# A change to a kernel

A Trainium2 kernel in raw Bass. Each change is traced through the code before it is run; then its result is given, and at the end why.

## The inputs

From the reference program:

~~~python
D_MODEL = 1024
BATCH = 1
SEQ = 256
DEPTH = 1
MEM_LEN = 256
POOL_WINDOWS = (2, 4, 8, 16)
POOL_GROUPS = 4
POOL_GROUP_DIM = D_MODEL // 8
POOL_DIM = POOL_GROUPS * POOL_GROUP_DIM
MLA_HEADS = 8
QK_NOPE_DIM = 128
QK_ROPE_DIM = 64
V_HEAD_DIM = 128
Q_LORA_RANK = 384
KV_LORA_RANK = 256
MLA_V_DIM = MLA_HEADS * V_HEAD_DIM
ROPE_THETA = 10000.0
Q_BLOCK = 128
XATTN_HEADS = 4
XATTN_HEAD_DIM = 128
XATTN_DIM = XATTN_HEADS * XATTN_HEAD_DIM
N_BRANCHES = 3
IN_SPLIT_SIZES = (POOL_DIM, Q_LORA_RANK, KV_LORA_RANK, QK_ROPE_DIM, XATTN_DIM, N_BRANCHES * D_MODEL)
D_IN = sum(IN_SPLIT_SIZES)
N_GROUPS = 4
EXPERTS_PER_GROUP = 8
N_EXPERTS = N_GROUPS * EXPERTS_PER_GROUP
TOP_K = 2
D_EXPERT = D_MODEL // 4
MOE_BLOCK = 128
RMS_EPS = 1e-6
NEG_INF = -1e30
N_HEADS = 16
HEAD_DIM = D_MODEL // N_HEADS
N_MIXERS = 2
CHUNK = 64
LEFT_CHUNKS = 8
BAND = (LEFT_CHUNKS + 1) * CHUNK
REL_CLIP = 128
N_REL = (CHUNK - 1) + REL_CLIP + 1
N_A_LAYERS = (DEPTH + N_MIXERS - 1) // N_MIXERS
def setup_inputs(seed=0):
    out = dict(first_inputs(seed))
    for name, value in second_inputs(seed + 1).items():
        if name != "x":
            out[name + "_2"] = value
    return out
def setup_inputs(seed=0):
    import zlib
    import numpy as np
    out = dict(_drawn_inputs(seed))
    spreads = {}
    factors = {'gate_b': 3.337,
     'mem_norm_g': 2.777,
     'b_router_group': 8.0,
     'b_router_expert': 2.71,
     'g_post_mix_2': 3.501,
     'g_pre_ffn_2': 3.595,
     'g_post_ffn_2': 4.84}
    for name, (base, spread) in spreads.items():
        noise = np.random.default_rng([zlib.crc32(name.encode()), seed]).standard_normal(out[name].shape)
        drawn = base * np.exp(spread * noise) if base else spread * noise
        out[name] = __import__('jax').numpy.asarray(drawn.astype(out[name].dtype))
    for name, factor in factors.items():
        out[name] = (out[name] * factor).astype(out[name].dtype)
    return out
~~~

## The kernel

This version passes the check below. Parts that the changes do not touch are left out, as marked.

~~~python
from contextlib import ExitStack
import numpy as np
import concourse.bass as bass
from concourse import mybir
F = mybir.dt.float32
FR = mybir.dt.float32r
I32 = mybir.dt.int32
ALU = mybir.AluOpType
ACT = mybir.ActivationFunctionType
AX = mybir.AxisListType.X
P = 128
RAW = 6
# ... lines 13 to 17 left out
EPS = 1e-6
# ... lines 19 to 24 left out
G_MIX, G_MEM, G_Q, G_KV, G_POOL, G_MIX2, G_FFN2, G_END = np.cumsum([0, 8, 8, 3, 2, 4, 8, 8]).tolist()
# ... lines 26 to 44 left out
class Queue:
    def __init__(self, sem, chained):
        self.sem, self.chained, self.items, self.n = sem, chained, [], 0
    def tok(self):
        return (self.sem, self.n)
    def __call__(self, fn, *waits, inc=1, free=False):
        waits = [w for w in waits if w is not None]
        if self.chained and not free and self.n:
            waits.append(self.tok())
        self.items.append((fn, waits, inc))
        self.n += inc
        return self.tok()
    def emit(self, eng):
        seen = {}
        for fn, waits, inc in self.items:
            need = {}
            for sem, val in waits:
                key = id(sem)
                if val > seen.get(key, 0) and val > need.get(key, (None, 0))[1]:
                    need[key] = (sem, val)
            for key, (sem, val) in need.items():
# ... lines 66 to 68 left out
            if inc:
                ins.then_inc(self.sem, inc)
class Banks:
    def __init__(self, tensors):
        self.t, self.free, self.order = tensors, [None] * len(tensors), list(range(len(tensors)))
# ... lines 74 to 76 left out
    def give(self, b, tok):
        self.free[b] = tok
        self.order.append(b)
def build(nc, x, mem, positions, w_in, gate_b, w_uq, w_uk, w_uv, pool_w, w_mem_kv, w_br_pool, w_br_mla,
          w_br_mem, w_out, w_gate_e, w_up_e, w_down_e, w_qkv, w_o, w_gate, w_up, w_down,
          gvec, grow, w_route, b_route, rel_ext, cst, cst_pool, out, force_general=False):
    ctx = ExitStack()
    with ctx:
        def sb(name, shape, dt=F):
            return ctx.enter_context(nc.sbuf_tensor(name, shape, dt))
# ... lines 87 to 93 left out
        def sp(fn, *waits):
            sp_items.append((fn, [w for w in waits if w is not None]))
        banks = Banks([ctx.enter_context(nc.psum_tensor(f"ps{i}", [P, 512], F)) for i in range(8)])
        def ps(b):
            return banks.t[b]
        raw = sb("raw", [P, RAW, 2048])
        with ExitStack() as rounded:
            wh, wl, fra, frb = (rounded.enter_context(nc.sbuf_tensor(n, s, FR)) for n, s in (
                ("wh", [P, PIECES, 1024]), ("wl", [P, PIECES, 1024]), ("fra", [P, 8192]), ("frb", [P, 4096])))
        ext = sb("ext", [P, EXT, 2048])
        hTh, hTl = (fra[:, a:a + 2048].rearrange("p (t n) -> p t n", t=8) for a in (0, 2048))
        mTh, mTl = (fra[:, a:a + 2048].rearrange("p (t n) -> p t n", t=8) for a in (4096, 6144))
        ymh, yml = (frb[:, a:a + 1024].rearrange("p (t n) -> p t n", t=4) for a in (0, 1024))
        yph, ypl = (frb[:, a:a + 1024].rearrange("p (t n) -> p t n", t=4) for a in (2048, 3072))
        X = sb("X", [P, 2, 1024])
        H = sb("H", [P, 2, 1024])
        junk = sb("junk", [P, 1024])
        C = sb("C", [P, C_END])
# ... lines 112 to 118 stand in the diff
        posi = sb("posi", [P, 2], I32)
        gb = sb("gb", [P, 2, 1024])
        rt = sb("rt", [P, 640])
        flag = sb("flag", [P, 1], I32)
        ident = C[:, C_ID:C_ID + P]
        def load(dst, src, *waits):
# ... lines 125 to 131 stand in the diff
        raw_count, raw_tok, slot_of = [0] * (RAW + EXT), {}, {}
        free_slots = [(i, None) for i in range(RAW)]
        units, pieces = [], []
        at = {"unit": 0, "piece": 0, "loaded": 0, "split": 0, "late": None, "late_sp": None, "experts": None}
        def unit(key, src, shape, split):
            units.append((key, src, shape, split))
            if split:
                per = max(1, 1024 // shape[1])
                for a in range(0, shape[0], per):
                    pieces.append((len(units) - 1, a, min(per, shape[0] - a)))
# ... lines 142 to 146 left out
        def issue():
            while at["loaded"] < len(units):
# ... lines 149 to 154 left out
                src = units[u][1]
                if u == at["late"]:
                    at["late_sp"] = len(sp_items)
                if len(src.shape) == 4:
                    parts = [(raw_view(u)[:, a, :].rearrange("p (b c) -> p b c", b=src.shape[2]), src[:, a])
                             for a in range(src.shape[1])]
                else:
                    parts = [(raw_view(u), src)]
                for dst, part in parts:
                    sp(lambda e, dst=dst, part=part, z=z: e.dma_start(dst, part).then_inc(s_raw[z], 16), tok)
# ... lines 165 to 211 left out
        def k8(w, c0, c1, key, split=True):
# ... lines 213 to 248 left out
        for c in (0, 2, 4, 1, 3, 5):
            k8(w_qkv[0], 512 * c, 512 * c + 512, ("qkv", c))
# ... lines 251 to 254 left out
        for c in range(12):
            if c < 11:
                for key, w in (("fg", w_gate), ("fu", w_up)):
                    unit((key, c), w[0].rearrange("(k p) n -> p k n", p=P)[:, :, 256 * c:256 * c + 256], (8, 256), True)
            if c:
# ... lines 260 to 266 stand in the diff
            for n, (a, b) in enumerate(pairs):
                last = n == len(pairs) - 1
                t = pe(lambda e, a=a, b=b, n=n, last=last: e.matmul(
# ... lines 270 to 276 stand in the diff
            if bs is None:
                bs = [banks.take() for _ in range(2)]
                first += [banks.free[b] for b in bs]
# ... lines 280 to 285 stand in the diff
                        for n, (a, w) in enumerate(((ah, h), (al, h), (ah, l))):
                            s0, s1 = k0 + kk == 0 and n == 0, k0 + kk == total - 1 and n == 2
                            end = s1 or (kk == k - 1 and i == 1 and n == 2)
                            tok = pe(lambda e, o=ps(bs[i])[:, 0:cols], a=a[:, k0 + kk, sl], w=w[:, kk, :],
                                     s0=s0, s1=s1: e.matmul(o, a, w, start=s0, stop=s1),
                                     t, *first, inc=1 if end else 0)
                            first = []
                done_piece(q, tok)
# ... lines 294 to 306 stand in the diff
                        for n, (a, w) in enumerate(((ah, h), (al, h), (ah, l))):
                            s0, s1 = k0 + kk == 0 and n == 0, k0 + kk == nk - 1 and n == 2
                            end = s1 or (kk == k - 1 and j == m - 1 and n == 2)
                            tok = pe(lambda e, o=ps(bs[j])[:, 0:256], a=a[:, k0 + kk, :], w=w[:, kk, sl],
                                     s0=s0, s1=s1: e.matmul(o, w, a, start=s0, stop=s1),
                                     t, *first, inc=1 if end else 0)
                            first = []
                done_piece(q, tok)
                k0 += k
                yield
            return bs, tok
        def whole(steps):
            while True:
                try:
                    next(steps)
                except StopIteration as end:
                    return end.value
        def beside(main, fill, n):
            for _ in main:
                for _ in range(n):
                    next(fill, None)
        def copy_out(o, b, src, *waits, eng=None):
            t = (eng or act)(lambda e: (e.copy if (eng or act) is act else e.tensor_copy)(o, src), *waits)
            banks.give(b, t)
            return t
        def split_out(oh, ol, b, src, *waits):
            t = act(lambda e: e.copy(oh, src), *waits)
            t = dve(lambda e: e.tensor_tensor(ol, src, oh.bitcast(F), ALU.subtract), t)
# ... lines 335 to 357 stand in the diff
                    b = banks.take()
# ... lines 359 to 397 stand in the diff
            for step in range(heads + 3):
                if step < heads:
                    b, t = scores(step)
                if 0 <= step - 2 < heads:
                    h = step - 2
                    parts, tn = norms.pop(h)
                    bt = banks.take()
                    for n, src in enumerate(parts):
                        t2 = pe(lambda e, bt=bt, n=n, src=src: e.transpose(ps(bt)[:, P * n:P * n + P], src, ident),
                                banks.free[bt], tn, inc=1 if n == len(parts) - 1 else 0)
                    s_free[h % 3] = t2
                    w = P * len(parts)
                    t3 = act(lambda e, bt=bt, h=h, w=w: e.copy(PT[h % 2][:, 0:w], ps(bt)[:, 0:w]), t2, pt_free[h % 2])
                    banks.give(bt, t3)
                    turned[h] = t3
                if step >= 3:
                    h = step - 3
                    tv = values(h, PT[h % 2], turned.pop(h))
                    pt_free[h % 2] = tv
                if step < heads:
                    view, mx, t = soften(step, b, t, S[step % 3], s_free[step % 3])
                    c = 4 * (step % 4)
                    for i in range(2):
                        t = act(lambda e, i=i, view=view, c=c, mx=mx: e.activation(
                            view[i][1], view[i][0], ACT.Exp, bias=mx[:, i:i + 1], scale=view[i][2],
                            accum_out=rt[:, c + i:c + i + 1]), t)
                    if view[0][3] is not None:
                        banks.give(view[0][3], t)
                    exps[step] = (view, c, t)
                if 0 <= step - 1 < heads:
                    h = step - 1
# ... lines 429 to 432 left out
                        tn = dve(lambda e, i=i, view=view, c=c: e.tensor_scalar(
                            view[i][1], view[i][1], rt[:, c + 2 + i:c + 3 + i], None, ALU.mult), t, free=True)
                    norms[h] = ([view[i][1][:, P * off:P * off + P] for i, off in view[2]], tn)
# ... lines 436 to 450 stand in the diff
        fr = [big[:, 8000:8064].rearrange("p (i c) -> p i c", i=2), big[:, 8064:8128].rearrange("p (i c) -> p i c", i=2)]
        posf = st[:, 92:94]
        dve(lambda e: e.tensor_copy(posf, posi[:, :]), d_pos)
        for i in range(2):
            dve(lambda e, i=i: e.tensor_scalar(fr[0][:, i, :], C[:, C_INVF:C_INVF + 32], posf[:, i:i + 1], None,
                                               ALU.mult), d_c)
        for f, shift in ((0, 0.25), (1, 0.0)):
            o = cs[:, f, :, :]
            dve(lambda e, shift=shift: e.tensor_scalar(fr[1], fr[0], float(1 / (2 * np.pi)), shift, ALU.mult, ALU.add))
            dve(lambda e: e.tensor_scalar(fr[1], fr[1], MAGIC, None, ALU.add))
            dve(lambda e: e.tensor_scalar(fr[1], fr[1], -MAGIC, None, ALU.add))
            for n, c in enumerate((TWO_PI_1, TWO_PI_2, TWO_PI_3)):
                src = fr[0] if n == 0 else o
                dve(lambda e, src=src, c=c, o=o: e.scalar_tensor_tensor(o, fr[1], -c, src, ALU.mult, ALU.add))
            if f == 0:
                dve(lambda e, o=o: e.tensor_scalar(o, o, float(np.pi / 2), None, ALU.add))
            dve(lambda e, o=o: e.tensor_scalar(o, o, PI_IN, -PI_IN, ALU.min, ALU.max))
        t_cs0 = dve.tok()
# ... lines 469 to 479 stand in the diff
        def x_scores(h):
            b = banks.take()
            for i in range(2):
# ... lines 483 to 485 left out
        def x_soften(h, b, t, s, sfree):
            mx = st[:, 80 + 2 * (h % 4):82 + 2 * (h % 4)]
# ... lines 488 to 501 left out
        cqT = big[:, 3072:3840].rearrange("p (t n) -> p t n", t=3)
        ckT = big[:, 3840:4352].rearrange("p (t n) -> p t n", t=2)
# ... lines 504 to 506 left out
        knT = big[:, 7936:9984].rearrange("p (t n) -> p t n", t=8)
        vv = H
        lat = big[:, 5888:6656].rearrange("p (i n) -> p i n", i=2)
        kr = big[:, 6656:6912].rearrange("p (i n) -> p i n", i=2)
        lat2 = big[:, 6912:7424].rearrange("p (i n) -> p i n", i=2)
        square = big[:, 7424:7936]
        L3 = [big[:, 8448 + 512 * z:8960 + 512 * z] for z in range(3)]
        toks = {}
        def latents():
            bs, t = yield from stream_tokens("qd", (hTh, hTl), 8, 384)
            rs, t = rstd([ps(b)[:, 0:384] for b in bs], 384, t, scratch=square)
            yield
            for i, b in enumerate(bs):
                t2 = dve(lambda e, i=i, b=b, rs=rs: e.tensor_scalar(lat[:, i, :], ps(b)[:, 0:384], rs[i], None,
# ... lines 521 to 527 stand in the diff
            yield
            for i, b in enumerate(bs):
                src = ps(b)
                dve(lambda e, i=i, src=src, rs=rs: e.tensor_scalar(lat2[:, i, :], src[:, 0:256], rs[i], None,
                                                                   ALU.mult), t, t_cs)
                x1, x2 = src[:, 256:288], src[:, 288:320]
                ct, sn = cosb[:, i, :], sinb[:, i, :]
                tm = L3[2][:, 128 * i:128 * i + 128]
# ... lines 536 to 538 left out
                t2 = dve(lambda e, x1=x1, sn=sn, tm=tm: e.tensor_tensor(tm[:, 96:128], x1, sn, ALU.mult), free=True)
                banks.give(b, t2)
                for z in (0, 64):
                    dve(lambda e, i=i, tm=tm, z=z: e.tensor_tensor(kr[:, i, z:z + 32], tm[:, 0:32], tm[:, 32:64],
                                                                   ALU.subtract), t2, free=True)
# ... lines 544 to 550 stand in the diff
                       inc=i)
            dve(lambda e: e.memset(krT[0][64:128, :], 0.0))
            dve(lambda e: e.memset(krT[1][0:64, :], 0.0))
            dve(lambda e, b=b: e.tensor_copy(krT[0][0:64, :], ps(b)[0:64, 0:256]), t)
            toks["kr"] = dve(lambda e, b=b: e.tensor_copy(krT[1][64:128, :], ps(b)[64:128, 0:256]), t)
            banks.give(b, toks["kr"])
            t_ck = act.tok()
            yield
            u, w, tw = next_raw("uqr")
            for i in range(2):
                b = banks.take()
                t = group(ps(b)[:, :], [(cqT[:, k, P * i:P * i + P], w[:, k, :]) for k in range(3)], banks.free[b],
# ... lines 563 to 567 left out
                ta, tb = (L3[z][:, 0:256].rearrange("p (h c) -> p h c", h=8) for z in (0, 1))
# ... lines 569 to 573 left out
                t2 = dve(lambda e, x1=x1, sn=sn, td=td: e.tensor_tensor(td, x1, sn, ALU.mult), free=True)
                banks.give(b, t2)
                dve(lambda e, o=o, ta=ta, tb=tb: e.tensor_tensor(o[:, :, 0:32], ta, tb, ALU.subtract), pe.tok())
                t2 = dve(lambda e, o=o, tc=tc, td=td: e.tensor_tensor(o[:, :, 32:64], tc, td, ALU.add), free=True)
# ... lines 578 to 648 left out
        merged = big[:, 0:2048].rearrange("p (i n) -> p i n", i=2)
# ... lines 650 to 681 left out
        def branch(br, c, y, nk, t_y):
            n = n_gate[0]
            n_gate[0] += 1
            src = gate_b[0, br:br + 1, 512 * c:512 * c + 512].to_broadcast([P, 512])
            t_gb = load(gbt[n % 2], src, gb_free[n % 2])
            bg, t_g = yield from stream_tokens(("gate", br, c), (hTh, hTl), 8, 512)
# ... lines 688 to 694 left out
            for i in range(2):
# ... lines 696 to 700 left out
                banks.give(bb[i], t)
                if br:
                    dve(lambda e, s=s, m=m: e.tensor_tensor(m, m, s, ALU.add))
        def middle():
            yield from pooling()
            t_yp = dve.tok()
            for c in range(2):
                yield from branch(0, c, (yph, ypl), 4, t_yp)
            for c in range(2):
                yield from branch(2, c, (ymh, yml), 4, t_ym)
        fill = middle()
        beside(attention(8, m_scores, m_soften, m_values, m_finish), fill, 2)
        t_mla = dve.tok()
# ... lines 714 to 745 stand in the diff
                      banks.free[b], act.tok())
        R = rt[:, 64:640]
        def col(a, n):
# ... lines 749 to 754 left out
        rank = C[:, C_RANK:C_RANK + 32].unsqueeze(1).to_broadcast([P, 2, 32])
        def bc(a, n):
            return a.to_broadcast([P, 2, n])
# ... lines 758 to 802 left out
        MO = big[:, 2560:4608].rearrange("p (i n) -> p i n", i=2)
# ... lines 804 to 811 left out
        def select(g):
            z = g % 2
            for i in range(2):
                s_ = sel[z][:, 128 * i:128 * i + 128].rearrange("p (e s) -> p e s", e=4)
                w_ = sel[z][:, 256 + 128 * i:384 + 128 * i].rearrange("p (e s) -> p e s", e=4)
                px = PX[:, i, 4 * g:4 * g + 4].unsqueeze(2).to_broadcast([P, 4, CAP])
                wt = W[:, i, 4 * g:4 * g + 4].unsqueeze(2).to_broadcast([P, 4, CAP])
                io = iota.unsqueeze(1).to_broadcast([P, 4, CAP])
# ... lines 820 to 823 left out
        def gather(g, t):
            z = g % 2
            for a in range(2):
                b = banks.take()
# ... lines 828 to 834 stand in the diff
            for i in range(2):
                tt = pe(lambda e, b=b, i=i: e.transpose(ps(b)[:, P * i:P * i + P], sel[z][:, 256 + P * i:384 + P * i], ident),
                        banks.free[b], inc=i)
            sel_free[z] = tt
            xe_tok[g] = copy_out(CM[z], b, ps(b)[:, 0:256], tt, cm_free[z])
        xe_free, cm_free = [None, None], [None, None]
        def experts(g):
            z = g % 2
            b = banks.take()
            for half_ in range(2):
                for t4 in range(4):
                    u, w, tw = next_raw(("eg", "eu")[half_])
                    w = w.rearrange("p e (k n) -> p e k n", k=2)
                    for k in range(2):
                        kk = 2 * t4 + k
                        for j in range(4):
                            end = k == 1 and j == 3
# ... lines 852 to 858 left out
            t2 = act(lambda e: e.activation(a_, ps(b)[:, 0:256], ACT.Silu), t, dve.tok())
            t2 = dve(lambda e: e.tensor_tensor(a_, a_, ps(b)[:, 256:512], ALU.mult), t2)
            banks.give(b, t2)
            return t2
        def experts_down(g, t2):
# ... lines 864 to 866 left out
            for k in range(2):
                t = pe(lambda e, b=b, k=k: e.transpose(ps(b)[:, P * k:P * k + P], a_[:, P * k:P * k + P], ident),
                       banks.free[b], t2, inc=k)
            t = copy_out(at_, b, ps(b)[:, 0:256], t)
            for c in range(2):
                b = banks.take()
                for k in range(2):
                    u, w, tw = next_raw("ed")
                    for j in range(4):
                        tt = pe(lambda e, b=b, w=w, k=k, j=j: e.matmul(
                            ps(b)[32 * j:32 * j + 32, :], at_[:, P * k + 32 * j:P * k + 32 * j + 32], w[:, j, :],
                            start=(k == 0), stop=(k == 1)), banks.free[b], tw, t, inc=1 if j == 3 else 0)
# ... lines 879 to 885 stand in the diff
                for c in range(2):
# ... lines 887 to 897 stand in the diff
            if g < 7:
                t_s = select(g + 1)
            t2 = experts(g)
            if g < 7:
                gather(g + 1, t_s)
            combine(g, experts_down(g, t2))
        fast = {q: q.n for q in (pe, act, dve)}
        marks = {q: len(q.items) for q in (pe, act, dve)}
        f_go, f_w, f_g, f_s, f_a, f_y, f_end = (sem(n) for n in ("f_go", "f_w", "f_g", "f_s", "f_a", "f_y", "f_end"))
        fast_pe, fast_dve = pe.tok(), dve.tok()
        AG = junk[:, 0:512].rearrange("p (k n) -> p k n", k=2)
        WC = T[0][:, 0:64].rearrange("p (i n) -> p i n", i=2)
        WD = T[0][:, 64:128].rearrange("p (i n) -> p i n", i=2)
# ... lines 911 to 953 left out
        def general_dve(e):
            chain = [0]
            e.wait_ge(*fast_pe)
            e.wait_ge(act.sem, fast[act])
# ... lines 958 to 964 stand in the diff
                e.sem_inc(f_go, 1)
                e.wait_ge(f_s, 1)
                e.sem_clear(f_s)
# ... lines 968 to 970 left out
                for i in range(2):
                    for c in range(2):
                        o = MO[:, i, 512 * c:512 * c + 512]
                        e.scalar_tensor_tensor(o, ps(2 + 2 * i + c)[:, :], WC[:, i, 0:1], o, ALU.mult,
                                               ALU.add).then_inc(f_end, 1)
                e.tensor_copy(WD[:, :, 0:31], WC[:, :, 1:32]).then_inc(f_end, 1)
                e.wait_ge(f_end, 5)
                e.tensor_copy(WC[:, :, 0:31], WD[:, :, 0:31]).then_inc(f_end, 1)
                e.wait_ge(f_end, 6)
# ... lines 980 to 996 stand in the diff
        qT = big[:, 4096:6144].rearrange("p (t n) -> p t n", t=8)
# ... lines 998 to 1004 stand in the diff
        def vals(c):
# ... lines 1006 to 1012 stand in the diff
        def r_scores(h):
            b = banks.take()
            o = 64 * (h % 2)
# ... lines 1016 to 1020 left out
        def r_soften(h, b, t, s, sfree):
            mx = st[:, 80 + 2 * (h % 4):82 + 2 * (h % 4)]
            dve(lambda e: e.scalar_tensor_tensor(s[:, 0:128], ps(b)[:, 0:128], 0.125, bias[:, h, 128:256], ALU.mult,
                                                 ALU.add), t, sfree, t_bias)
# ... lines 1025 to 1036 left out
        def r_finish(h, t):
            if h % 2:
                b = pv_bank[0]
                split_out(mTh[:, h // 2, :], mTl[:, h // 2, :], b, ps(b)[:, 0:256], t)
        def second_half():
            yield from qk(1)
            yield from qk(3)
            yield from vals(1)
        def first_o():
            for c in range(2):
                o_banks.append((yield from stream_tokens(("o", 0, c), (mTh, mTl), 4, 512, toks["o"], total=8))[0])
        o_banks = []
        att = attention(16, r_scores, r_soften, r_values, r_finish)
# ... lines 1050 to 1056 stand in the diff
            next(att)
# ... lines 1058 to 1103 stand in the diff
                    t2 = act(lambda e, s=s, b=bg[j]: e.activation(s, ps(b)[:, 0:256], ACT.Silu), tt, dve.tok())
                    banks.give(bg[j], t2)
                    t2 = dve(lambda e, s=s, o=o, b=bu[j]: e.tensor_tensor(o, s, ps(b)[:, 0:256], ALU.mult), t2)
                    banks.give(bu[j], t2)
                    t2 = act(lambda e, o=o, j=j, z=z: e.copy(ah[z][:, j, :], o), t2, a_free[z])
                    t2 = dve(lambda e, o=o, j=j, z=z: e.tensor_tensor(al[z][:, j, :], o, ah[z][:, j, :].bitcast(F),
                                                                      ALU.subtract), t2)
# ... lines 1111 to 1125 stand in the diff
            q.emit(eng)
            general(eng, body)
            q.items = rest
            q.emit(eng)
        def emit_sp(eng, items, seen):
            for fn, waits in items:
                for s, val in waits:
# ... lines 1133 to 1139 left out
        def _(e):
# ... lines 1141 to 1144 left out
            e.wait_ge(s_out, 32)
        @block.tensor
        def _(e):
            emit(e, pe, marks[pe], general_pe)
        @block.scalar
        def _(e):
            emit(e, act, marks[act], general_act)
        @block.vector
        def _(e):
            emit(e, dve, marks[dve], general_dve)
        @block.gpsimd
        def _(e):
            pool.emit(e)
def kernel(**inputs):
# ... lines 1159 to 1162 left out
    def cols(*names):
# ... lines 1164 to 1185 left out
    args = [nc.dram_tensor(f"in_{n}", v.shape, _mybir.dt.from_np(v.dtype), kind="ExternalInput").ap()
            for n, v in arrays.items()]
    args.append(nc.dram_tensor("out_0", (1, 256, 1024), _mybir.dt.float32, kind="ExternalOutput").ap())
# ... lines 1189 to 1191 left out
~~~

## The check

Each version is built for the chip and then run in the instruction-level simulator with its race detector on. The run must end, and the outputs must be finite and agree with the reference within bounds. A version can fail by a data race, a semaphore race, a deadlock, NaN or inf, wrong values, a read of memory that it has not written, or a refusal by the build. The simulator fills memory that was never written with NaN and refuses most reads of bytes that still belong to an earlier tile. The race detector takes semaphore waits and drains, with what follows from them, as order. Queue order serves between TensorE's matmuls and transposes, except in the row-tile case below; on another engine it does not order a compute instruction's write after an earlier compute instruction's read, whatever the distance. It also counts as data races, when nothing orders them, two engines on one PSUM bank and 32-partition quadrant, reads included; two matmuls from different row tiles of one tiling mode into one bank and quadrant; and two Pool instructions in which different Q7 cores both read or both write the same 16 partitions, the cores being counted from each operand's start partition. A wait on an engine's compute instruction covers its earlier compute instructions. Most reads of SBUF or PSUM bytes last written under another tensor's name are refused, padding included.

## Change 1, to the kernel above

~~~diff
--- before.py
+++ after.py
@@ -112,7 +112,9 @@
         G = sb("G", [P, G_END])
         st = sb("st", [P, 96])
         big = sb("big", [P, 9984])
-        S = [sb(f"S{i}", [P, 512]) for i in range(3)]
+        S3 = sb("S3", [P, 3, 512])
+        S = [S3[:, i, :] for i in range(3)]
+        scr = S3[:, 0:2, :].rearrange("p a n -> p (a n)")
         T = S
         PT = [junk[:, 0:512], junk[:, 512:1024]]
         cs = sb("cs", [P, 2, 2, 32])
@@ -125,7 +127,8 @@
             s = sem(f"d_{len(sp_items)}")
             sp(lambda e: e.dma_start(dst, src).then_inc(s, 16), *waits)
             return (s, 16)
-        d_mem = load(H[:, :, :], mem.rearrange("a (i p) n -> p (a i) n", p=P))
+        mv, xv_ = (v.rearrange("a (i p) n -> p (a i) n", p=P) for v in (mem, x))
+        d_mem = [load(H[:, i, :], mv[:, i, :]) for i in range(2)]
         d_g = load(G[:, :], gvec)
         d_c = load(C[:, :], cst)
         s_raw = [sem(f"s_raw{i}") for i in range(RAW + EXT)]
@@ -260,7 +263,7 @@
                 unit(("fd", c - 1), w_down[0, 256 * c - 256:256 * c, :].rearrange("(k p) n -> p k n", p=P), (2, 1024),
                      True)
         issue()
-        d_x = load(X[:, :, :], x.rearrange("a (i p) n -> p (a i) n", p=P))
+        d_x = [load(X[:, i, :], xv_[:, i, :]) for i in range(2)]
         d_pos = load(posi[:, :], positions)
         def group(o, pairs, *waits, check=True):
             t = None
@@ -270,7 +273,7 @@
                     o, a, b, start=(n == 0), stop=last, skip_group_check=not check),
                     *(waits if n == 0 else ()), inc=1 if last else 0)
             return t
-        def stream_tokens(key, aT, nk, cols, *waits, k0=0, total=None, bs=None):
+        def stream_tokens(key, aT, nk, cols, *waits, k0=0, total=None, bs=None, later=None):
             ah, al = aT
             total = total or nk
             first = list(waits)
@@ -280,6 +283,8 @@
             stop_k = k0 + nk
             while k0 < stop_k:
                 q, h, l, t, _, k = next_piece(key)
+                assert not (later and k0 < 4 < k0 + k)
+                first += [later] if k0 >= 4 else []
                 for kk in range(k):
                     for i in range(2):
                         sl = slice(P * i, P * i + P)
@@ -294,13 +299,15 @@
                 k0 += k
                 yield
             return bs, tok
-        def stream_features(key, aT, nk, cols, *waits):
+        def stream_features(key, aT, nk, cols, *waits, later=None):
             ah, al = aT
             m = cols // P
             bs = [banks.take() for _ in range(m)]
             first, k0 = list(waits) + [banks.free[b] for b in bs], 0
             while k0 < nk:
                 q, h, l, t, _, k = next_piece(key)
+                assert not (later and k0 < 4 < k0 + k)
+                first += [later] if k0 >= 4 else []
                 for kk in range(k):
                     for j in range(m):
                         sl = slice(P * j, P * j + P)
@@ -335,23 +342,40 @@
             banks.give(b, t)
             return t
         stat = [0]
-        def rstd(parts, width, *waits, scratch=None):
-            n = len(parts)
+        half = st[:, 88:90]
+        pool_last = [pool(lambda e: e.memset(half, -0.5))]
+        def columns():
             c = 8 * (stat[0] % 10)
             stat[0] += 1
-            ss, r = st[:, c:c + n], st[:, c + 4:c + 4 + n]
-            t = pool_last[0]
+            return st[:, c:c + 8]
+        def square_act(acc, part, width, *waits, scratch=None):
+            o = junk[:, 0:width] if scratch is None else scratch[:, 0:width]
+            return act(lambda e: e.activation(o, part, ACT.Square, accum_out=acc), pool_last[0], *waits)
+        def square_dve(acc, part, width, *waits):
+            return dve(lambda e: e.tensor_tensor_reduce(scr[:, 0:width], part, part, 1.0, 0.0, ALU.mult, ALU.add, acc),
+                       pool_last[0], pe.tok(), *waits)
+        def root(ss, r, width, *waits, more=None):
+            if more is not None:
+                pool(lambda e: e.tensor_tensor(ss, ss, more, ALU.add), *waits)
+            pool(lambda e: e.tensor_scalar(ss, ss, 1.0 / width, EPS, ALU.mult, ALU.add), *waits, dve.tok())
+            t = pool(lambda e: e.tensor_tensor(r, ss, half[:, 0:ss.shape[1]], ALU.pow))
+            pool_last[0] = t
+            return t
+        def rstd(parts, width, *waits, scratch=None):
+            k, n = columns(), len(parts)
             for i, part in enumerate(parts):
-                t = act(lambda e, i=i, part=part: e.activation((junk if scratch is None else scratch)[:, 0:width], part, ACT.Square,
-                                                               accum_out=ss[:, i:i + 1]), t, *waits)
-            t = pool(lambda e: e.tensor_scalar(ss, ss, 1.0 / width, EPS, ALU.mult, ALU.add), t, dve.tok())
-            t = pool(lambda e: e.tensor_tensor(r, ss, half[:, 0:n], ALU.pow), t)
-            pool_last[0] = t
-            return [r[:, i:i + 1] for i in range(n)], t
-        half = st[:, 88:92]
-        pool_last = [pool(lambda e: e.memset(half, -0.5))]
-        def transposed(src, nt, gcol, store, *waits, tmp=None):
-            t = None
+                t = square_act(k[:, i:i + 1], part, width, *waits, scratch=scratch)
+            t = root(k[:, 0:n], k[:, 4:4 + n], width, t)
+            return [k[:, 4 + i:5 + i] for i in range(n)], t
+        def rstd_halves(parts, width, w0, w1, one="dve"):
+            k = columns()
+            ss = [k[:, i:i + 1] for i in range(2)]
+            r = [k[:, 4 + i:5 + i] for i in range(2)]
+            a0 = square_act(ss[0], parts[0], width, *w0)
+            a1 = (square_dve if one == "dve" else square_act)(ss[1], parts[1], width, *w1)
+            return r, [root(ss[0], r[0], width, a0), root(ss[1], r[1], width, a1)]
+        def transposed(src, nt, gcol, keep_to, *waits, halves=None):
+            toks_ = {}
             for i in range(2):
                 for a in range(0, nt, 4):
                     k = min(4, nt - a)
@@ -359,39 +383,31 @@
                     for j in range(k):
                         t = pe(lambda e, b=b, i=i, a=a, j=j: e.transpose(
                             ps(b)[:, P * j:P * j + P], src[:, i, P * (a + j):P * (a + j) + P], ident),
-                            banks.free[b], *waits, inc=1 if j == k - 1 else 0)
+                            banks.free[b], *waits, halves[i] if halves else None, inc=1 if j == k - 1 else 0)
                     v = ps(b)[:, 0:k * P].rearrange("p (k n) -> p k n", k=k)
+                    o = [d[:, a:a + k, P * i:P * i + P] for d in keep_to]
                     if gcol is None:
-                        t = store(b, a, k, i, v, t)
+                        t = act(lambda e, o=o, v=v: e.copy(o[0], v), t)
+                        if len(o) == 2:
+                            t = dve(lambda e, o=o, v=v: e.tensor_tensor(o[1], v, o[0].bitcast(F), ALU.subtract), t)
                     else:
-                        tb = (tmp or T)[i]
-                        tv = tb[:, 0:k * P].rearrange("p (k n) -> p k n", k=k)
-                        g = G[:, gcol + a:gcol + a + k].unsqueeze(2).to_broadcast([P, k, P])
-                        t = dve(lambda e, tv=tv, v=v, g=g: e.tensor_tensor(tv, v, g, ALU.mult), t, act.tok(), pe.tok())
-                        banks.give(b, t)
-                        t = store(None, a, k, i, tv, t)
-            return t
-        def keep_split(dh, dl):
-            def store(b, a, k, i, v, t):
-                o = [d[:, a:a + k, P * i:P * i + P] for d in (dh, dl)]
-                t = act(lambda e: e.copy(o[0], v), t)
-                t = dve(lambda e: e.tensor_tensor(o[1], v, o[0].bitcast(F), ALU.subtract), t)
-                if b is not None:
+                        t0 = t
+                        for j in range(k):
+                            g = G[:, gcol + a + j:gcol + a + j + 1]
+                            t = act(lambda e, o=o, v=v, g=g, j=j: e.activation(o[0][:, j, :], v[:, j, :], ACT.Copy,
+                                                                              scale=g), t0, free=True)
+                        for j in range(k if len(o) == 2 else 0):
+                            g = G[:, gcol + a + j:gcol + a + j + 1]
+                            t2 = dve(lambda e, o=o, v=v, g=g, j=j: e.scalar_tensor_tensor(
+                                o[1][:, j, :], v[:, j, :], g, o[0][:, j, :].bitcast(F), ALU.mult, ALU.subtract),
+                                t, free=True)
+                        t = t2 if len(o) == 2 else t
                     banks.give(b, t)
-                return t
-            return store
-        def keep(d):
-            def store(b, a, k, i, v, t):
-                t = act(lambda e: e.copy(d[:, a:a + k, P * i:P * i + P], v), t)
-                if b is not None:
-                    banks.give(b, t)
-                return t
-            return store
-        def scaled(dst, src, rs, *waits):
-            t = None
-            for i in range(2):
-                t = dve(lambda e, i=i: e.tensor_scalar(dst[:, i, :], src[:, i, :], rs[i], None, ALU.mult), *waits)
-            return t
+                    toks_[a] = t
+            return [toks_[a] for a in range(0, nt, 4)]
+        def scaled(dst, src, rs, ts, *waits):
+            return [dve(lambda e, i=i: e.tensor_scalar(dst[:, i, :], src[:, i, :], rs[i], None, ALU.mult), ts[i], *waits)
+                    for i in range(2)]
         def attention(heads, scores, soften, values, finish):
             s_free, pt_free = [None] * 3, [None] * 2
             exps, norms, turned = {}, {}, {}
@@ -436,15 +452,15 @@
                 if step >= 3:
                     finish(step - 3, tv)
                 yield
-        rs, t = rstd([H[:, 0, :], H[:, 1, :]], 1024, d_mem)
+        rs, t = rstd_halves([H[:, 0, :], H[:, 1, :]], 1024, [d_mem[0]], [d_mem[1]])
         t = scaled(H, H, rs, t)
-        t_mT = transposed(H, 8, G_MEM, keep_split(mTh, mTl), t, d_c, d_g)
+        t_mT = transposed(H, 8, G_MEM, (mTh, mTl), d_c, d_g, halves=t)
         t_h0 = pe.tok()
         xkT = big[:, 0:1024].rearrange("p (t n) -> p t n", t=4)
         xv = big[:, 1024:2048].rearrange("p (t n) -> p t n", t=2)
         xqT = big[:, 2048:3072].rearrange("p (t n) -> p t n", t=4)
-        bs, t = whole(stream_features(("mkv", 0), (mTh, mTl), 8, 512, t_mT, act.tok()))
-        rs, t2 = rstd([X[:, 0, :], X[:, 1, :]], 1024, d_x)
+        bs, t = whole(stream_features(("mkv", 0), (mTh, mTl), 8, 512, t_mT[0], later=t_mT[1]))
+        rs, t2 = rstd_halves([X[:, 0, :], X[:, 1, :]], 1024, [d_x[0]], [d_x[1]])
         for j, b in enumerate(bs):
             copy_out(xkT[:, j, :], b, ps(b)[:, 0:256], t)
         t2 = scaled(H, X, rs, t2, t_h0)
@@ -469,11 +485,11 @@
         cosb = cs[:, 0, :, :]
         sinb = cs[:, 1, :, :]
         bs, t = whole(stream_tokens(("mkv", 1), (mTh, mTl), 8, 512))
-        t_hT = transposed(H, 8, G_MIX, keep_split(hTh, hTl), t2)
+        t_hT = transposed(H, 8, G_MIX, (hTh, hTl), halves=t2)
         for i, b in enumerate(bs):
             copy_out(xv[:, i, :], b, ps(b)[:, :], t)
         t_cs = act(lambda e: e.activation(cs[:, :, :, :], cs[:, :, :, :], ACT.Sin), t_cs0)
-        bs, t = whole(stream_features("xq", (hTh, hTl), 8, 512, t_hT))
+        bs, t = whole(stream_features("xq", (hTh, hTl), 8, 512, t_hT[0], later=t_hT[1]))
         for j, b in enumerate(bs):
             t_xq = copy_out(xqT[:, j, :], b, ps(b)[:, 0:256], t)
         XS = float(128 ** -0.5)
@@ -521,7 +537,7 @@
                                                                     ALU.mult), t)
                 banks.give(b, t2)
             bs, tt = yield from stream_tokens("kvd", (hTh, hTl), 8, 320)
-            transposed(lat, 3, G_Q, keep(cqT), t2, tmp=L3)
+            transposed(lat, 3, G_Q, (cqT,), t2)
             t_cq = act.tok()
             yield
             rs, t = rstd([ps(b)[:, 0:256] for b in bs], 256, tt, scratch=square)
@@ -544,7 +560,7 @@
                     t3 = dve(lambda e, i=i, tm=tm, z=z: e.tensor_tensor(kr[:, i, z + 32:z + 64], tm[:, 64:96],
                                                                         tm[:, 96:128], ALU.add), t2, free=True)
             yield
-            transposed(lat2, 2, G_KV, keep(ckT), t3, tmp=L3)
+            transposed(lat2, 2, G_KV, (ckT,), t3)
             b = banks.take()
             for i in range(2):
                 t = pe(lambda e, i=i, b=b: e.transpose(ps(b)[:, P * i:P * i + P], kr[:, i, :], ident), banks.free[b], t3,
@@ -714,32 +730,29 @@
         whole(fill)
         for c in range(2):
             whole(branch(1, c, (mTh, mTl), 8, t_mla))
-        t = transposed(merged, 8, None, keep_split(hTh, hTl), dve.tok())
+        t = transposed(merged, 8, None, (hTh, hTl), dve.tok())
         t_sb = pe.tok()
-        d_gffn = load(gb[:, 0, :], grow[0:1, :].to_broadcast([P, 1024]), t)
-        d_gfin = load(gb[:, 1, :], grow[1:2, :].to_broadcast([P, 1024]), t)
+        d_gffn = load(gb[:, 0, :], grow[0:1, :].to_broadcast([P, 1024]), t[1])
+        d_gfin = load(gb[:, 1, :], grow[1:2, :].to_broadcast([P, 1024]), t[1])
+        t_x = [None, None]
         wr = big[:, 0:288].rearrange("p (k n) -> p k n", k=8)
         d_wr = load(wr, w_route.rearrange("p (k n) -> p k n", k=8), t_sb)
         d_br = load(rt[:, 0:36], b_route.to_broadcast([P, 36]), dve.tok())
         for c in range(2):
-            bs, tt = whole(stream_tokens(("out", c), (hTh, hTl), 8, 512, t))
+            bs, tt = whole(stream_tokens(("out", c), (hTh, hTl), 8, 512, t[0], later=t[1]))
             for i, b in enumerate(bs):
                 xs = X[:, i, 512 * c:512 * c + 512]
-                t2 = dve(lambda e, xs=xs, b=b: e.tensor_tensor(xs, xs, ps(b)[:, :], ALU.add), tt)
+                t_x[i] = t2 = dve(lambda e, xs=xs, b=b: e.tensor_tensor(xs, xs, ps(b)[:, :], ALU.add), tt)
                 banks.give(b, t2)
         for z in range(EXT):
             free_slots.append((RAW + z, pe.tok()))
         issue()
         h2T = big[:, 512:2560].rearrange("p (t n) -> p t n", t=8)
-        rs, t = rstd([X[:, 0, :], X[:, 1, :]], 1024, t2)
-        HN = big[:, 2560:4608].rearrange("p (i n) -> p i n", i=2)
-        scaled(HN, X, rs, t, pe.tok())
-        for i in range(2):
-            t = dve(lambda e, i=i: e.tensor_tensor(
-                H[:, i, :].rearrange("p (k c) -> p k c", k=8), HN[:, i, :].rearrange("p (c k) -> p k c", k=8),
-                gb[:, 0, :].rearrange("p (c k) -> p k c", k=8), ALU.mult), d_gffn)
-        t_h2 = t
-        t = transposed(H, 8, None, keep(h2T), t, d_wr)
+        rs, t = rstd_halves([X[:, 0, :], X[:, 1, :]], 1024, [t_x[0]], [t_x[1]])
+        t_h2 = [dve(lambda e, i=i: e.scalar_tensor_tensor(
+            H[:, i, :].rearrange("p (k c) -> p k c", k=8), X[:, i, :].rearrange("p (c k) -> p k c", k=8), rs[i],
+            gb[:, 0, :].rearrange("p (c k) -> p k c", k=8), ALU.mult, ALU.mult), t[i], d_gffn) for i in range(2)]
+        t = transposed(H, 8, None, (h2T,), d_wr, halves=t_h2)
         b = banks.take()
         for i in range(2):
             t = group(ps(b)[:, 64 * i:64 * i + 36], [(h2T[:, k, P * i:P * i + P], wr[:, k, :]) for k in range(8)],
@@ -828,7 +841,7 @@
                 for j in range(4):
                     tt = group(ps(b)[:, P * j:P * j + P],
                                [(H[:, i, P * (4 * a + j):P * (4 * a + j) + P], sel[z][:, P * i:P * i + P]) for i in range(2)],
-                               banks.free[b], t, t_h2)
+                               banks.free[b], t, *t_h2)
                 t3 = copy_out(XE[z][:, 4 * a:4 * a + 4, :], b, ps(b)[:, :].rearrange("p (j n) -> p j n", j=4), tt,
                               xe_free[z])
             b = banks.take()
@@ -879,7 +892,7 @@
                     release(u, tt)
                 t_y = copy_out(YE[:, 512 * c:512 * c + 512], b, ps(b)[:, :], tt, ye_free[0])
             return t_y
-        ye_free = [None]
+        ye_free, t_mo = [None], [None, None]
         def combine(g, t_y):
             z = g % 2
             for i in range(2):
@@ -887,11 +900,10 @@
                     b = banks.take()
                     t = group(ps(b)[:, :], [(CM[z][:, P * i:P * i + P], YE[:, 512 * c:512 * c + 512])], banks.free[b], t_y)
                     o = MO[:, i, 512 * c:512 * c + 512]
-                    if g == 0:
-                        t = dve(lambda e, o=o, b=b: e.tensor_copy(o, ps(b)[:, :]), t)
-                    else:
-                        t = dve(lambda e, o=o, b=b: e.tensor_tensor(o, o, ps(b)[:, :], ALU.add), t)
+                    prior = X[:, i, 512 * c:512 * c + 512] if g == 0 else o
+                    t = dve(lambda e, o=o, b=b, prior=prior: e.tensor_tensor(o, prior, ps(b)[:, :], ALU.add), t)
                     banks.give(b, t)
+                t_mo[i] = t
             ye_free[0] = cm_free[z] = pe.tok()
         gather(0, select(0))
         for g in range(8):
@@ -958,7 +970,7 @@
             e.wait_ge(*fast_dve)
             e.tensor_copy(WC, W).then_inc(f_end, 1)
             e.wait_ge(f_end, 1)
-            e.memset(MO, 0.0).then_inc(f_end, 1)
+            e.tensor_copy(MO, X[:, :, :]).then_inc(f_end, 1)
             e.wait_ge(f_end, 2)
             e.sem_clear(f_end)
             with e.Fori(0, 32):
@@ -980,17 +992,15 @@
                 e.sem_clear(f_end)
             e.sem_inc(f_go, 1)
         split_upto(at["piece"] + AHEAD, pe.tok())
-        for i in range(2):
-            t = dve(lambda e, i=i: e.tensor_tensor(X[:, i, :], X[:, i, :], MO[:, i, :], ALU.add))
-        rs, t = rstd([X[:, 0, :], X[:, 1, :]], 1024, t)
-        scaled(X, X, rs, t)
-        for i in range(2):
-            t = dve(lambda e, i=i: e.tensor_tensor(X[:, i, :], X[:, i, :], gb[:, 1, :], ALU.mult), d_gfin)
-        d_pm = load(gb[:, 0, :], grow[2:3, :].to_broadcast([P, 1024]), t)
-        d_pf = load(gb[:, 1, :], grow[3:4, :].to_broadcast([P, 1024]))
-        rs, t = rstd([X[:, 0, :], X[:, 1, :]], 1024, t)
+        t_all = dve.tok()
+        rs, t = rstd_halves([MO[:, 0, :], MO[:, 1, :]], 1024, [t_mo[0]], [t_mo[1]])
+        t = [dve(lambda e, i=i: e.scalar_tensor_tensor(X[:, i, :], MO[:, i, :], rs[i], gb[:, 1, :], ALU.mult, ALU.mult),
+                 t[i], d_gfin) for i in range(2)]
+        d_pm = load(gb[:, 0, :], grow[2:3, :].to_broadcast([P, 1024]), t_all)
+        d_pf = load(gb[:, 1, :], grow[3:4, :].to_broadcast([P, 1024]), t[1])
+        rs, t = rstd_halves([X[:, 0, :], X[:, 1, :]], 1024, [t[0]], [t[1]], one="act")
         t = scaled(H, X, rs, t, pe.tok())
-        t = transposed(H, 8, G_MIX2, keep_split(hTh, hTl), t)
+        t_h = transposed(H, 8, G_MIX2, (hTh, hTl), halves=t)
         bias = big[:, 0:4096].rearrange("p (h n) -> p h n", h=16)
         d_bias = load(bias, rel_ext, dve.tok(), pe.tok())
         t_bias = pool(lambda e: e.memset(bias[0:64, :, 192:256], NEG), d_bias)
@@ -998,7 +1008,7 @@
         kT = big[:, 6144:8192].rearrange("p (t n) -> p t n", t=8)
         v2_ = H
         def qk(c):
-            bs, tt = yield from stream_features(("qkv", c), (hTh, hTl), 8, 512, t_h)
+            bs, tt = yield from stream_features(("qkv", c), (hTh, hTl), 8, 512, t_h[0], later=t_h[1])
             for j, b in enumerate(bs):
                 d = (qT, kT)[c // 2][:, 4 * (c % 2) + j, :]
                 copy_out(d, b, ps(b)[:, 0:256], tt)
@@ -1006,7 +1016,6 @@
             bs, tt = yield from stream_tokens(("qkv", 4 + c), (hTh, hTl), 8, 512)
             for i, b in enumerate(bs):
                 toks["q", c] = copy_out(v2_[:, i, 512 * c:512 * c + 512], b, ps(b)[:, :], tt)
-        t_h = t
         whole(qk(0))
         whole(qk(2))
         whole(vals(0))
@@ -1050,7 +1059,7 @@
         fill = second_half()
         for step in range(8):
             next(att)
-            for _ in range(2):
+            for _ in range(2 - step % 2):
                 next(fill, None)
         whole(fill)
         for step in range(8, 12):
@@ -1058,46 +1067,56 @@
         toks["o"] = dve.tok()
         beside(att, first_o(), 1)
         t_o = dve.tok()
+        def squares(k, c, i, b, t):
+            return square_act(k[:, 2 * c + i:2 * c + i + 1], ps(b)[:, :], 512, t)
+        def add_normed(k, bs, tsq, row, d_row, done):
+            tr = [root(k[:, i:i + 1], k[:, 4 + i:5 + i], 1024, tsq[i], more=k[:, 2 + i:3 + i]) for i in range(2)]
+            out_t = []
+            for i in range(2):
+                for c in range(2):
+                    b = bs[c][i]
+                    hs = H[:, i, 512 * c:512 * c + 512]
+                    t = dve(lambda e, hs=hs, b=b, i=i, c=c: e.scalar_tensor_tensor(
+                        hs, ps(b)[:, :], k[:, 4 + i:5 + i], gb[:, row, 512 * c:512 * c + 512], ALU.mult, ALU.mult),
+                        tr[i], d_row, free=c > 0)
+                    banks.give(b, t)
+                out_t.append(dve(lambda e, i=i: e.tensor_tensor(X[:, i, :], X[:, i, :], H[:, i, :], ALU.add), t))
+                done(i, out_t[i])
+            return out_t
+        k_o, tsq = columns(), {}
+        tt = None
         for c in range(2):
-            bs, tt = whole(stream_tokens(("o", 4, c), (mTh, mTl), 4, 512, t_o, k0=4, total=8, bs=o_banks[c]))
-            for i, b in enumerate(bs):
-                t = copy_out(H[:, i, 512 * c:512 * c + 512], b, ps(b)[:, :], tt)
-        def add_normed(row, d_row):
-            rs, t = rstd([H[:, 0, :], H[:, 1, :]], 1024, act.tok(), dve.tok())
-            for i in range(2):
-                dve(lambda e, i=i: e.scalar_tensor_tensor(H[:, i, :], H[:, i, :], rs[i], gb[:, row, :], ALU.mult,
-                                                          ALU.mult), t, d_row)
-                t = dve(lambda e, i=i: e.tensor_tensor(X[:, i, :], X[:, i, :], H[:, i, :], ALU.add))
-            return t
-        t = add_normed(0, d_pm)
-        rs, t = rstd([X[:, 0, :], X[:, 1, :]], 1024, t)
+            _, t1 = whole(stream_tokens(("o", 4, c), (mTh, mTl), 4, 512, t_o, k0=4, total=8, bs=o_banks[c]))
+            for i in range(2):
+                tsq[i] = squares(k_o, c, i, o_banks[c][i], t1)
+        t = add_normed(k_o, o_banks, tsq, 0, d_pm, lambda i, t: None)
+        rs, t = rstd_halves([X[:, 0, :], X[:, 1, :]], 1024, [t[0]], [t[1]], one="act")
         t = scaled(H, X, rs, t)
-        t = transposed(H, 8, G_FFN2, keep_split(hTh, hTl), t)
+        t_h = transposed(H, 8, G_FFN2, (hTh, hTl), halves=t)
         acc = [banks.take() for _ in range(4)]
         ah = [frb[:, 512 * z:512 * z + 512].rearrange("p (k n) -> p k n", k=2) for z in range(2)]
         al = [frb[:, 1024 + 512 * z:1536 + 512 * z].rearrange("p (k n) -> p k n", k=2) for z in range(2)]
-        a_free = [None, None]
-        pend = []
+        a_free, acc_tok = [None, None], {}
         def ffn_down(c, t):
             z = c % 2
-            q, h, l, tp, _, k = None, None, None, None, None, None
             for k in range(2):
                 q, h, l, tp, _, _ = next_piece(("fd", c))
                 for i in range(2):
                     sl = slice(P * i, P * i + P)
                     for cc in range(2):
                         for n, (a, w) in enumerate(((ah, h), (al, h), (ah, l))):
-                            end = i == 1 and cc == 1 and n == 2
+                            end = n == 2 and (c == 10 or (i == 1 and cc == 1))
                             tok = pe(lambda e, b=acc[2 * i + cc], a=a[z][:, k, sl], w=w[:, 0, 512 * cc:512 * cc + 512],
                                      s0=(c == 0 and k == 0 and n == 0), s1=(c == 10 and k == 1 and n == 2):
                                      e.matmul(ps(b)[:, :], a, w, start=s0, stop=s1),
                                      tp, t, banks.free[acc[2 * i + cc]] if c == 0 else None, inc=1 if end else 0)
+                        acc_tok[i, cc] = tok
                 done_piece(q, tok)
             a_free[z] = tok
         for c in range(12):
             z = c % 2
             if c < 11:
-                bg, _ = whole(stream_features(("fg", c), (hTh, hTl), 8, 256, t))
+                bg, _ = whole(stream_features(("fg", c), (hTh, hTl), 8, 256, t_h[0], later=t_h[1]))
                 bu, tt = whole(stream_features(("fu", c), (hTh, hTl), 8, 256))
                 for j in range(2):
                     s, o = S[j][:, 0:256], S[j][:, 256:512]
@@ -1111,15 +1130,14 @@
             if c:
                 ffn_down(c - 1, t_a)
             t_a = t2
+        k_f = columns()
         for i in range(2):
             for cc in range(2):
-                b = acc[2 * i + cc]
-                t = copy_out(H[:, i, 512 * cc:512 * cc + 512], b, ps(b)[:, :], pe.tok())
-        add_normed(1, d_pf)
+                tsq[i] = squares(k_f, cc, i, acc[2 * i + cc], acc_tok[i, cc])
         s_out = sem("s_out")
         ov = out.rearrange("a (i p) n -> p (a i) n", p=P)
-        for i in range(2):
-            sp(lambda e, i=i: e.dma_start(ov[:, i, :], X[:, i, :]).then_inc(s_out, 16), dve.tok())
+        add_normed(k_f, [[acc[cc], acc[2 + cc]] for cc in range(2)], tsq, 1, d_pf,
+                   lambda i, t: sp(lambda e: e.dma_start(ov[:, i, :], X[:, i, :]).then_inc(s_out, 16), t))
         def emit(eng, q, mark, body):
             rest = q.items[mark:]
             q.items = q.items[:mark]
~~~

### Trace

1. The hunks in order.
 - `S` becomes three views of one tensor `S3`. `scr` is the flat view of its first two slots, 1024 columns.
 - `mem` and `x` loads split per half, so `d_mem` and `d_x` become lists.
 - `stream_tokens` and `stream_features` get `later`, waited from `k0 >= 4`.
 - `rstd` is rebuilt on `columns`, `square_act` and `root`; `square_dve` and `rstd_halves` are new; `half` shrinks to `st[:, 88:90]`.
 - `transposed` writes its targets directly, scaling by `G` on ScalarE, and returns a token per group of four. `keep`, `keep_split` and `tmp` go.
 - Callers at the start, in the latents and before the MoE block follow. The two FFN gain steps merge into one `scalar_tensor_tensor` from `X` (`t_h2`).
 - `combine` seeds `MO` from `X`; the general path copies `X` into `MO`; the final norm reads `MO`.
 - Second half: squares straight from PSUM, a new `add_normed`, tokens per accumulator bank, output DMAs per half, and a changed fill rate.

2. `scr` and `S3`. Does `scr` overwrite something still being read? `square_dve` writes slots 0 and 1 on the chained DVE queue and waits `pe.tok()`, covering earlier TensorE reads. Both names lie in the same tensor `S3`, so no foreign name is read. No space grows: three tensors of 512 columns become one of 1536. Some users of `T` are left out, so only the printed ones are closed.

3. The `st` columns. `columns` gives `c = 8 * (stat[0] % 10)`, at most 72, so it uses `st[:, 0:80]`. The `mx` columns are 80 to 87, `half` is 88:90, and `posf` is 92:94. In `root`, `half[:, 0:ss.shape[1]]` needs one or two columns. For `add_normed`, `squares` writes column `2*c + i`, so the columns for i = 0 are 0 and 2, and `more=k[:, 2+i:3+i]` is column 2. The results sit at 4 and 5. These indices close.

4. `root` order. The old pow operation passed the preceding Pool token; the new one passes none. Whether the Pool queue was created chained is in left-out lines, so this stays open and carries no verdict. The accumulators are waited for: `a0` or `a1` by ScalarE token, and the DVE one by `dve.tok()`.

5. `transposed` with a gain. The ScalarE operations are `free=True` and wait on `t0`, the PE token of the transposes. Could they overwrite `hTh` while a matmul reads it? That token covers earlier PE instructions, so no. DVE then waits for the last ScalarE token `t`, and the Trainium skill's TensorE page states that ACT and DVE are strict FIFO; the counted semaphore covers all k of them. ScalarE and DVE therefore never meet in the bank, and `banks.give(b, t)` carries the last reader. `G` was awaited by PE before `t0`. The formula `v*g - hi` is the old low part. One PSUM operand enters each DVE instruction. This place closes.

6. `later`. Pieces have `per = max(1, 1024 // shape[1])`: with 512 columns k0 runs 0, 2, 4, 6, and with 256 it runs 0, 4. The assertion never meets a piece straddling 4. `toks_[0]` is overwritten on i = 1, so it covers both halves of features 0 to 3; `toks_[4]` covers 4 to 7. At `k0 >= 4`, `first += [later]` puts the wait on the next matmul. Closed.

7. Deferred evaluation. `Queue.__call__` does `self.items.append((fn, waits, inc))`, and the functions are used only in `emit`, called inside the block functions at the end of `build`. Any name a lambda does not bind is looked up then. Which new lambdas leave a reassigned name free?
 - `square_act`, `root`, `scaled`: their free names are locals of one call or, like `half`, never reassigned. Closed.
 - `transposed`: `o`, `v`, `g`, `j` are defaults. Closed.
 - `add_normed`: `hs`, `b`, `i`, `c` are defaults, and `k`, `row` are parameters. Closed.
 - `combine`: `prior=prior` is bound. Closed.
 - `t_h2 = [dve(lambda e, i=i: e.scalar_tensor_tensor(... rs[i], gb[:, 0, :]...` binds `i` but not `rs`.
 - `t = [dve(lambda e, i=i: e.scalar_tensor_tensor(X[:, i, :], MO[:, i, :], rs[i], ...` likewise.

8. What is `rs` at emission? Both lambdas stand in the body of `build`, so `rs` is `build`'s own variable. It is assigned again afterwards: `rs, t = rstd_halves([MO[:, 0, :], ...` , then `rs, t = rstd_halves([X[:, 0, :], X[:, 1, :]], 1024, [t[0]], [t[1]], one="act")` before `G_MIX2`, then the same call before `G_FFN2`. The list comprehension runs the calls to `dve` early, but not the lambdas' bodies. The removed code avoided this: it went through `scaled(HN, X, rs, t, pe.tok())`, whose `rs` is a parameter, and then multiplied by `gb` without `rs`. The lines in `latents` write `rs=rs`. So both new instructions take the last `rs`, that of the FFN norm.

9. Which bytes are those? The printed `columns` calls in build order are: memory, x, query latent, KV latent, h2, MO, pre-mix norm of layer two, `k_o`, FFN norm, `k_f`. The FFN norm is the ninth, `stat[0] = 8`, c = 64, so `rs` is `st[:, 68:69]` and `st[:, 69:70]`. If left-out code made one more call, it would be c = 72 and columns 76 and 77.

10. Are these written before `t_h2` runs? At that time the chip has done calls 1 to 5: columns up to 39 (up to 47 with one more). The pow that fills 68 and 69 comes from the FFN norm, near the end of the kernel. `mx` starts at 80, and no printed line writes 64 to 79 earlier. The DVE instruction waits `t[i]`, the Pool token for columns 36 and 37, so it is not blocked; it simply reads other columns. Those bytes are the simulator's NaN fill.

11. What follows? `H` = X times NaN times gain, in every element. `transposed(H, 8, None, (h2T,), ...)` carries it into `h2T`, the router group multiplies it, and `gather` multiplies `H` into the experts. The final norm from `MO` reads the same unfilled columns, since its lambda has the same free `rs`, so `X` becomes NaN whatever the routing does. Is this first a data race instead? The later Pool operations that write 68 and 69 wait `dve.tok()`, so the early read is ordered before them. No deadlock follows, as the waits were fixed at call time.

12. Remaining places. The output DMAs wait `out_t[i]`, which is the final DVE add of that half, and total 32 on `s_out`. `acc_tok` is incremented on every n == 2 for c == 10, so each bank has its own token. Bank reuse in `add_normed` gives after the DVE read, and the ScalarE square of the same bank precedes it through `tr[i]`. In the seed, `MO` starts as `X`, and the removed later add goes with it. These close.

13. Weighing. The Pool chaining in step 4 is unseen. The late-bound `rs` is certain on every schedule: the h2 gain step reads `st` columns nothing has filled, and the NaN passes into `H`, the router and the output. A strict refusal of never-written bytes would be the alternative label, but the simulator's described treatment is the NaN fill. The forecast is NaN on the way.

Verdict before the run: it produces NaN or inf (chance of passing: 4 in 100).

### Result

The version read memory that it had not written, or went out of bounds.

~~~text
RuntimeError: Attempt to read data for sbuf tensor st (id: 17) accessed memory that's uninitialized
~~~

## Trying a fix

Steps 7 to 10 found this fault: the message's `st`, "uninitialized", is the early read of columns 68 and 69, likely those, through the late-bound `rs`. The repair must bind each norm's own `rs` when the lambda is made; the `MO` norm has the same slip.

~~~diff
--- before.py
+++ after.py
@@ -750,5 +750,5 @@
         h2T = big[:, 512:2560].rearrange("p (t n) -> p t n", t=8)
         rs, t = rstd_halves([X[:, 0, :], X[:, 1, :]], 1024, [t_x[0]], [t_x[1]])
-        t_h2 = [dve(lambda e, i=i: e.scalar_tensor_tensor(
+        t_h2 = [dve(lambda e, i=i, rs=rs: e.scalar_tensor_tensor(
             H[:, i, :].rearrange("p (k c) -> p k c", k=8), X[:, i, :].rearrange("p (c k) -> p k c", k=8), rs[i],
             gb[:, 0, :].rearrange("p (c k) -> p k c", k=8), ALU.mult, ALU.mult), t[i], d_gffn) for i in range(2)]
@@ -995,5 +995,5 @@
         t_all = dve.tok()
         rs, t = rstd_halves([MO[:, 0, :], MO[:, 1, :]], 1024, [t_mo[0]], [t_mo[1]])
-        t = [dve(lambda e, i=i: e.scalar_tensor_tensor(X[:, i, :], MO[:, i, :], rs[i], gb[:, 1, :], ALU.mult, ALU.mult),
+        t = [dve(lambda e, i=i, rs=rs: e.scalar_tensor_tensor(X[:, i, :], MO[:, i, :], rs[i], gb[:, 1, :], ALU.mult, ALU.mult),
                  t[i], d_gfin) for i in range(2)]
         d_pm = load(gb[:, 0, :], grow[2:3, :].to_broadcast([P, 1024]), t_all)
~~~

Each lambda now keeps the list returned by its own `rstd_halves`, and `t[i]` is the token of the Pool instruction that fills that column, so both reads find written bytes. The patch adds no instruction, wait or space. What remains is a fault that the stop hid: the order of the Pool instructions in `root`, whose queue is created in left-out lines, or an unseen user of `T` beside `scr`. A pass is the likelier outcome. Chance of passing: 82 in 100.

The patched version passed the check.

The patched version passed the check, so binding `rs` in both lambdas cures the fault; it was not run on a chip. It gives up nothing of the change and adds no wait. No run tested either hunk alone, so the `MO` hunk is not proven by itself. The columns 68 and 69 rest on a count that left-out lines could alter, as the cause's "likely" allows. The pass bears out the order in `root`.

## Why change 1 failed

The deciding rule is in the code and in Python: a stored lambda resolves its free names when it is called, and `emit` calls it only at the end of `build`. Before the change these two norms passed `rs` into `scaled` as a parameter, and the step with `gb` did not use it. On a chip both instructions would scale by the wrong columns, whatever those hold (not run).

The trace in hindsight. Not quite right: the cause was found, but the forecast was NaN and the run was stopped at an uninitialized read. Steps 7 to 10 decided it.

Step 13 draws the wrong label, "The forecast is NaN on the way", from the NaN fill. The check does describe that fill, but it also lists a read of memory that was not written as a failure of its own, and the message is that refusal. The NaN path of step 11 was therefore not seen in a run.

Step 9 rests on printed `columns` calls; left-out code could add some. The message names `st` but no columns, so it does not settle the count. Step 4's doubt about the Pool queue's chaining raises no fault in the patched version, which keeps those lines; the left-out line itself stays unseen.

To carry over. When a stored lambda uses a name from outside it, check that the lambda binds the value or that the name is not reassigned before the stored functions are called. A value that a change moves out of a function's parameter is one such case.
